# A change to a kernel

A Trainium2 kernel in Tile for eight cores. Each change is traced through the code before it is run; then its result is given, and at the end why.

## The inputs

From the reference program:

~~~python
D_MODEL = 1024
BATCH = 1
SEQ = 256
DEPTH = 2
HEAD_DIM = 64
HEADS_A = 8
HEADS_B = 8
HEADS_C = 8
WIDTH = HEADS_A * HEAD_DIM
N_BRANCH = 3
ROPE_DIM = HEAD_DIM // 4
ROPE_THETA = 500000.0
MOBA_BLOCK = 256
MOBA_TOPK = 3
MOBA_Q_CHUNK = 32
IDX_HEADS = 8
IDX_DIM = 64
DSA_TOPK_MAX = 256
Q_BLOCK = 128
RMS_EPS = 1e-6
SECTION_SIZES = (
    WIDTH, WIDTH, WIDTH, WIDTH,
    WIDTH, WIDTH, WIDTH, WIDTH,
    WIDTH, WIDTH, WIDTH, WIDTH,
    IDX_HEADS * IDX_DIM, IDX_DIM, IDX_HEADS,
    HEADS_C,
    N_BRANCH * D_MODEL,
)
D_IN = sum(SECTION_SIZES)
SPLIT_POINTS = tuple(int(v) for v in np.cumsum(SECTION_SIZES)[:-1])
kernel_name = "hybrid_moba_dsa_fox_gated_trunk"
_drawn_inputs = setup_float32
def setup_float32(seed: int = 0) -> dict:
    key = jax.random.key(0)
    ks = jax.random.split(key, 8)
    x = jax.random.normal(ks[0], (BATCH, SEQ, D_MODEL), jnp.float32)
    norm_gain = 1.0 + 0.05 * jax.random.normal(ks[1], (DEPTH, D_MODEL), jnp.float32)
    w_in = jax.random.normal(ks[2], (DEPTH, D_MODEL, D_IN), jnp.float32) * D_MODEL ** -0.5
    forget_bias = 3.0 + 0.5 * jax.random.normal(ks[3], (DEPTH, HEADS_C), jnp.float32)
    w_branch = jax.random.normal(ks[4], (DEPTH, N_BRANCH, WIDTH, D_MODEL), jnp.float32) * WIDTH ** -0.5
    w_out = jax.random.normal(ks[5], (DEPTH, D_MODEL, D_MODEL), jnp.float32) * (0.5 * D_MODEL ** -0.5)
    final_gain = 1.0 + 0.05 * jax.random.normal(ks[6], (D_MODEL,), jnp.float32)
    return {"x": x, "norm_gain": norm_gain, "w_in": w_in, "forget_bias": forget_bias,
            "w_branch": w_branch, "w_out": w_out, "final_gain": final_gain}
def setup_float32(seed=0):
    import zlib
    import numpy as np
    out = dict(_drawn_inputs(seed))
    spreads = {}
    factors = {'norm_gain': 4.025}
    for name, (base, spread) in spreads.items():
        noise = np.random.default_rng([zlib.crc32(name.encode()), seed]).standard_normal(out[name].shape)
        drawn = base * np.exp(spread * noise) if base else spread * noise
        out[name] = __import__('jax').numpy.asarray(drawn.astype(out[name].dtype))
    for name, factor in factors.items():
        out[name] = (out[name] * factor).astype(out[name].dtype)
    return out
def setup_inputs():
    return {k: jnp.asarray(v).astype(jnp.bfloat16) for k, v in setup_float32(0).items()}
~~~

## The kernel

This version passes the check below. Parts that the changes do not touch are left out, as marked.

~~~python
import math
import numpy as np
import ml_dtypes
import concourse.bass as bass
import concourse.tile as tile
from concourse import mybir
from concourse.masks import make_identity
F32 = mybir.dt.float32
BF = mybir.dt.bfloat16
F16 = mybir.dt.float16
ALU = mybir.AluOpType
ACT = mybir.ActivationFunctionType
AX = mybir.AxisListType
NEG = -1.0e30
MARK = -3.0e38
EPS = 1e-6
def input_shard_spec():
    c8 = ("core_a", "core_b", "hbm")
    return {
        "w_branch": (None, None, None, c8),
        "w_out": (None, None, c8),
        "forget_bias": (None, c8),
        "final_gain": (c8,),
    }
def _tables():
# ... lines 26 to 29 left out
    C = np.ones((64, 256), np.float32)
    S = np.zeros((64, 256), np.float32)
# ... lines 32 to 44 left out
    Z = np.zeros((128, 144), np.float32)
# ... lines 46 to 56 left out
def kernel(tc, ins, outs):
    with tc.manual_schedule():
        _kernel(tc, ins, outs)
def _kernel(tc, ins, outs):
    nc = tc.nc
    out = outs[0]
    V, A, PE, G = nc.vector, nc.scalar, nc.tensor, nc.gpsimd
# ... lines 64 to 72 left out
    RS = 0.125 ** 0.5
    from contextlib import ExitStack
    from itertools import chain
    with ExitStack() as es:
# ... lines 77 to 79 left out
        tmp = es.enter_context(tc.sbuf_pool(name="tmp", bufs=3))
        pj = es.enter_context(tc.psum_pool(name="ps", bufs=2))
        pa = es.enter_context(tc.psum_pool(name="pa", bufs=4))
        pn = es.enter_context(tc.psum_pool(name="ps2", bufs=2))
        g16 = cst.tile([8, 128], BF, name="g16")
        nc.scalar.dma_start(out=g16[:], in_=ins["norm_gain"][0].rearrange("(k p) -> k p", p=128))
        eye = cst.tile([128, 128], BF, name="eye")
        make_identity(nc, eye[:])
        xn = sb.tile([128, 2, 1024], BF, name="xn")
        for j in range(2):
            nc.sync.dma_start(out=xn[:, j, :], in_=x_in[128 * j:128 * j + 128, :])
        fc = cst.tile([128, 273], F32, name="fc")
        bfc = cst.tile([128, 8, 128], BF, name="bfc")
        I1, I2 = bfc[:, 0, :], bfc[:, 0:2, :].rearrange("p a b -> p (a b)")
        BQ, BT = bfc[:, 2, :], bfc[:, 3, :]
        TRI = bfc[:, 4, :]
        TRIF = bfc[:, 4:6, :].rearrange("p a b -> p (a b)")
        FUL = bfc[:, 5, :]
        NEGI = bfc[:, 6, :]
        PERM = bfc[:, 7, :]
        I32, ONE1 = fc[:, 0:128], fc[:, 272:273]
        rope = cst.tile([128, 512], F32, name="rope")
# ... lines 102 to 105 left out
        KI, WI, FI, MG = 6656, 6720, 6728, 6736
        WT, WN, WM, WB, WO = [], [], [], [], []
        own = {}
        def weights(l):
            WT.append(wp.tile([128, 8, 4, 128], BF, name=f"wt{l}"))
            WN.append(wp.tile([128, 8, 386], BF, name=f"wn{l}"))
            WM.append(wp.tile([128, 8, 3, 128], BF, name=f"wm{l}"))
            WB.append(wp.tile([128, 3, 4, 128], BF, name=f"wb{l}"))
            WO.append(wp.tile([128, 8, 128], BF, name=f"wo{l}"))
# ... lines 115 to 118 left out
        def load(dst, src, gate=False):
            if gate:
                G.memset(dst if len(dst.shape) == 2 else dst[:, 0], 0.0)
            nc.sync.dma_start(out=dst, in_=src)
        def sect(l, off, n, dyn=True):
            W = w_in[l].rearrange("(k p) c -> p k c", p=128)
            return W[:, :, bass.ds(pid * n + off, n)] if dyn else W[:, :, off:off + n]
        def load_a(l, gate=False):
            load(WT[l][:, :, 0, 0:64], sect(l, offs["qi"], 64), gate)
            if l:
                load(WT[l][:, :, 0, 64:128], sect(l, KI, 64, False))
        def load_c(l, gate=False):
            load(WT[l][:, :, 1, 0:64], sect(l, offs["qC"], 64), gate)
            load(WT[l][:, :, 1, 64:128], sect(l, offs["kC"], 64))
        def load_wf(l):
            with nc.allow_non_contiguous_dma("two columns"):
                load(WN[l][:, :, 192:193], sect(l, WI, 1))
                load(WN[l][:, :, 193:194], sect(l, FI, 1))
        def load_qk(l, t, gate=False):
            for h, c in enumerate("AB"):
                load(WT[l][:, :, 2 + t, 64 * h:64 * h + 64], sect(l, offs["qk"[t] + c], 64), gate and h == 0)
        def load_vg(l, lo, hi, gate=False):
            for n in range(lo, hi):
                c = 64 * n + 2 * (n // 3)
                load(WN[l][:, :, c:c + 64], sect(l, offs["vg"[n // 3] + "ABC"[n % 3]], 64), gate and n == lo)
        def load_m(l, n, gate=False):
            load(WM[l][:, :, n, :], sect(l, MG + 1024 * n, 128), gate)
        def load_b(l, gate=False):
            load(WB[l][:], w_br[l].rearrange("n (p a) c -> p n a c", a=4), gate)
        def load_o(l, gate=False):
            load(WO[l][:], w_o[l].rearrange("(k p) c -> p k c", p=128), gate)
# ... lines 150 to 158 left out
        own["fb"] = cst.tile([128, 2], BF, name="fb")
        with nc.allow_non_contiguous_dma("tiny"):
            load(own["fb"][:], ins["forget_bias"].rearrange("l o -> o l").to_broadcast([128, 2]))
        own["cz"] = cst.tile([80, 256], F32, name="cz")
# ... lines 163 to 166 left out
        def load_small():
            own["xo"] = sb.tile([128, 2, 128], BF, name="xo")
            load(own["xo"][:], x_in[:, bass.ds(pid * 128, 128)].rearrange("(j p) d -> p j d", p=128))
            with nc.allow_non_contiguous_dma("tiny"):
                own["g1"] = cst.tile([128, 1], BF, name="g1")
                load(own["g1"][:], ins["norm_gain"][1:2, bass.ds(pid * 128, 128)].rearrange("o p -> p o"))
                own["fg"] = cst.tile([128, 128], BF, name="fg")
                load(own["fg"][:], ins["final_gain"].rearrange("(o p) -> o p", o=1).to_broadcast([128, 128]))
        D = {}
        shared = []
        def dst(name, shape, dt):
            D[name] = sb.tile(shape, dt, name="d_" + name)
            shared.append(D[name][:])
        for l in range(2):
            dst(f"qi{l}", [128, 2, 2, 8, 16], F16)
            dst(f"w{l}", [128, 2], F32)
            dst(f"mk{l}", [128, 3, 128], BF)
            for n in "ACB":
                dst(f"o{n}{l}", [128, 8 if l == 0 else 4, 256], F16)
        for j in range(2):
            for n in ("mg0", "ml0", "mg1", "fx"):
                dst(f"{n}{j}", [128, 8, 128], F16)
            D[f"fs{j}"] = sb.tile([128, 9], F32, name=f"d_fs{j}")
            shared.append(D[f"fs{j}"][:, 0:8])
        dst("xh", [128, 8, 256], F16)
        dst("xl", [128, 8, 256], F16)
        dst("ss", [8, 256], F32)
        nsem = len(shared) + 2
        with tc.collective(replica_groups=groups, shared_outs=shared, sems=nsem) as cc:
            sems = dict(zip([*D.keys(), "xh1", "xl1"], cc.sems))
            def send(name, src, half=None, **kw):
                d = D[name][:, 0:8] if name[:2] == "fs" else D[name][:] if half is None else D[name][:, :, 128 * half:128 * half + 128]
                sem = sems[name + "1" if half else name]
                inc = cc.remote_dma_broadcast_einops(d, src, remote_sem=sem, **kw)
                cc.wait_inc(sem, inc, acquire=[d])
            mhalf = cst.tile([128, 2], F32, name="mhalf")
            G.memset(mhalf[:], -0.5)
            thr = cst.tile([80, 1], F32, name="thr")
# ... lines 205 to 207 left out
            hb = cst.tile([48, 64], F32, name="hb")
            G.memset(hb[:], 0.0)
            VHs = []
            for l in range(2):
                VH = sb.tile([128, 2, 3, 65], F16, name=f"VH{l}")
                G.memset(VH[:, :, :, 64:65], 1.0)
                VHs.append(VH)
            I16 = cst.tile([128, 128], F16, name="I16")
            G.tensor_copy(I16[:], eye[:])
            wz = cst.tile([128, 256], BF, name="wz")
            V.memset(wz[:], 0.0)
            wa = cst.tile([1, 8], F32, name="wa")
            V.memset(wa[:], 0.0)
            A.activation(wa[:], wa[:], ACT.Exp)
            def warm(p, n):
                for _ in range(n):
                    PE.matmul(p[:], wz[:, 128:256], wz[:, 0:p.shape[1]], start=True, stop=True, skip_group_check=True)
            XH = sb.tile([128, 8, 256], BF, name="XH0")
            XL = sb.tile([128, 8, 256], BF, name="XL0")
            ss = sb.tile([128, 2], F32, name="ss0")
            p_a0 = pj.tile([128, 256], F32, name="pj", tag="pj")
            warm(p_a0, 11)
            mm = lambda o, lt, rr, st=False, sp=False: PE.matmul(o, lt, rr, start=st, stop=sp, skip_group_check=True)
            H = [slice(128 * j, 128 * j + 128) for j in range(2)]
            gp = pn.tile([128, 8], BF, name="pn", tag="pn")
            PE.transpose(gp[:], g16[:], eye[0:8, 0:8])
            gTf = cst.tile([128, 8], F32, name="gTf")
            A.activation(gTf[:], gp[:], ACT.Copy)
            junk = tmp.tile([128, 1024], BF, name="junk", bufs=2)
            V.scalar_tensor_tensor(junk[:], xn[:, 0, :], 1.0, xn[:, 0, :], ALU.mult, ALU.mult, accum_out=ss[:, 0:1])
            p_b0 = pj.tile([128, 256], F32, name="pj", tag="pj")
            for k in range(8 + 3):
                if k < 8:
                    pt = pa.tile([128, 256], BF, name="at", tag="at")
                    for j in range(2):
                        PE.transpose(pt[:, H[j]], xn[:, j, 128 * k:128 * k + 128], eye[:])
                    A.activation(XH[:, k, :], pt[:], ACT.Copy, scale=gTf[:, k:k + 1])
                    V.scalar_tensor_tensor(XL[:, k, :], pt[:], gTf[:, k:k + 1], XH[:, k, :], ALU.mult, ALU.subtract)
                if k == 3:
                    warm(p_a0, 7)
# ... lines 248 to 252 left out
            junk = tmp.tile([128, 1024], BF, name="junk", bufs=2)
            A.activation(junk[:], xn[:, 1, :], ACT.Square, accum_out=ss[:, 1:2])
            def norm_r(l, ss_ap):
                ms = sb.tile([128, 2], F32, name=f"ms{l}")
                if l == 1:
                    A.activation(ms[:], ss_ap, ACT.Copy, scale=1.0 / 1024, bias=EPS)
                else:
                    G.tensor_scalar(ms[:], ss_ap, 1.0 / 1024, EPS, ALU.mult, ALU.add)
                r = sb.tile([128, 2], F32, name=f"r{l}")
                G.tensor_tensor(r[:], ms[:], mhalf[:], ALU.pow)
                return r
            fbf = cst.tile([128, 2], F32, name="fbf")
            for l in range(2):
                hp = l == 0
                wt, wn, wm, wb, wo = WT[l], WN[l], WM[l], WB[l], WO[l]
                if l == 1:
                    XH, XL = D["xh"], D["xl"]
                VH = VHs[l]
                def proj_t(t, two, mid=None, p=None, half=8):
                    p = p or pj.tile([128, 256], F32, name="pj", tag="pj")
                    X = (XH, XL) if two else (XH,)
                    w = wt[:, :, t, :] if t < 4 else wm[:, :, t - 4, :]
                    n = 8 * len(X)
                    for i in range(n):
                        if i == half and mid:
                            mid()
                        mm(p[:], w[:, i % 8, :], X[i // 8][:, i % 8, :], i == 0, i == n - 1)
                    return p
                st = {}
                def sums():
                    sp = pn.tile([128, 2], F32, name="pn", tag="pn")
                    for j in range(2):
                        PE.matmul(sp[:, j:j + 1], D["ss"][:, 128 * j:128 * j + 128], ONE1[0:8], start=True, stop=True)
                    st["r"] = norm_r(1, sp[:])
                r = None
                sh = tmp.tile([128, 256], F32, name="sh", tag="sh")
                u = tmp.tile([128, 256], F32, name="u", tag="u")
                rb = sb.tile([128, 256], F32, name=f"rb{l}")
                rh = sb.tile([128, 2], F32, name=f"rh{l}")
                rk = sb.tile([80, 128], F32, name=f"rk{l}")
                Cr = sb.tile([128, 256], F32, name=f"Cr{l}")
                Sr = sb.tile([128, 256], F32, name=f"Sr{l}")
                TA = sb.tile([128, 2, 256], F16, name=f"TA{l}")
                TC = sb.tile([64, 2, 2, 256], F16, name=f"TC{l}")
                TQ = sb.tile([128, 2, 256], F16, name=f"TQ{l}")
                TK = sb.tile([128, 2, 256], F16, name=f"TK{l}")
                uc = tmp.tile([64, 2, 256], F32, name="uc", tag="uc", bufs=1)
                wf = sb.tile([128, 2], F32, name=f"wf{l}")
                z = sb.tile([128, 2], F32, name=f"z{l}")
                az = sb.tile([128, 2], F32, name=f"az{l}")
                lf = sb.tile([128, 2], F32, name=f"lf{l}")
                lh = sb.tile([128, 2, 2], F16, name=f"lh{l}")
                rw = sb.tile([128, 2, 256], F32, name=f"rw{l}")
                wk = [sb.tile([80, 128], F32, name=f"wk{l}{i}") for i in range(3)]
                VL = sb.tile([128, 2, 3, 64], F16, name=f"VL{l}") if hp else None
                sg = sb.tile([128, 2, 3, 64], F32, name=f"sg{l}")
                qd, wd = D[f"qi{l}"], D[f"w{l}"]
                cz1 = own["cz"][:, 128:256]
                def spread_r():
                    rbp = pn.tile([128, 256], F32, name="pn", tag="pn")
                    for j in range(2):
                        PE.matmul(rbp[:, 128 * j:128 * j + 128], r[:, j:j + 1].to_broadcast([128, 128]), I32, start=True, stop=True)
                    return rbp
                def rope_a(p, lo=0):
# ... lines 317 to 321 left out
                    E = G if c.stop < 256 else V
# ... lines 323 to 329 left out
                def tables(rbp):
                    A.activation(rb[:], rbp[:], ACT.Copy, scale=RS)
                    if not hp:
                        G.tensor_copy(rk[:], rb[0:80, 0:128])
# ... lines 334 to 344 left out
                def qk_c(p):
                    for h in range(2):
                        V.tensor_tensor(uc[:, h, :] if hp else TC[:, 0, h], p[64 * h:64 * h + 64], rb[64 * h:64 * h + 64], ALU.mult)
                    if hp:
                        A.activation(TC[:, 0], uc[:], ACT.Copy)
                def send_w(cols):
                    for j in range(2):
                        if not (hp and j == 0):
                            V.tensor_copy(wf[:, j:j + 1], cols[j][:, 0:1])
                    send(f"w{l}", wf[:], rearrange="R (S p) j -> S (R p) j")
                def forget(cols):
                    if l == 0:
                        V.tensor_copy(fbf[:], own["fb"][:])
                    for j in range(2 if l == 0 else 0):
                        V.tensor_scalar(z[:, j:j + 1], cols[j][:, 1:2], r[:, j:j + 1], fbf[:, l:l + 1], ALU.mult, ALU.add)
                    A.activation(az[:], z[:], ACT.Abs)
                    A.activation(az[:], az[:], ACT.Exp, scale=-1.0)
                    A.activation(az[:], az[:], ACT.Ln, bias=1.0)
                def forget_end():
                    V.scalar_tensor_tensor(lf[:], z[:], 0.0, az[:], ALU.min, ALU.subtract)
                    yield
                    V.tensor_copy(lh[:, 0], lf[:])
                    yield
                    V.tensor_tensor(lh[:, 1], lf[:], lh[:, 0], ALU.subtract)
                    yield
                def roped(p, th):
                    sh = tmp.tile([128, 256], F32, name="shp", tag="shp", bufs=2)
                    pc = tmp.tile([128, 256], F32, name="pc", tag="pc", bufs=2)
                    V.stream_shuffle(sh[:], p[:], swap)
                    A.activation(pc[:], p[:], ACT.Copy)
                    G.tensor_tensor(pc[:], pc[:], Cr[:], ALU.mult)
                    yield
                    V.tensor_tensor(sh[:], sh[:], Sr[:], ALU.mult)
                    G.tensor_tensor(pc[:], pc[:], sh[:], ALU.add)
                    A.activation(th[:, 0, :], pc[:], ACT.Copy)
                    if hp:
                        G.tensor_tensor(th[:, 1, :], pc[:], th[:, 0, :], ALU.subtract)
                    yield
                def roped_pe(p, th):
                    pc = tmp.tile([128, 256], F16, name="pch", tag="pch", bufs=2)
                    A.activation(pc[:], p[:], ACT.Copy)
                    yield
                    rot = pa.tile([128, 256], F32, name="at", tag="at")
                    mm(rot[:], PERM, pc[:], True, True)
                    sh = tmp.tile([128, 256], F32, name="shp", tag="shp", bufs=2)
                    A.activation(sh[:], rot[:], ACT.Copy)
                    G.tensor_tensor(th[:, 1, :], pc[:], Cr[:], ALU.mult)
                    G.tensor_tensor(sh[:], sh[:], Sr[:], ALU.mult)
                    G.tensor_tensor(th[:, 0, :], th[:, 1, :], sh[:], ALU.add)
                    yield
                def idx():
                    for j in (1, 0):
                        n = 128 * (j + 1)
                        p = pa.tile([128, 256], F32, name="at", tag="at")
                        for i, (a, b) in enumerate([(0, 0), (0, 1), (1, 0)]):
                            PE.matmul(p[:, 0:n], qd[64:128, a, j, :, :].rearrange("q r p -> q (r p)"), TA[64:128, b, 0:n], start=i == 0, stop=i == 2)
                        V.tensor_scalar(rw[:, j, 0:n], p[:, 0:n], 0.0, wd[:, j:j + 1], ALU.max, ALU.mult)
                def sel():
                    isc = pa.tile([80, 128], F32, name="at", tag="at")
                    mm(isc[:], I1[0:80, 0:80], own["czb"][:], True)
                    for b, (j, ko) in enumerate([(1, 0), (1, 128), (0, 0)]):
                        mm(isc[:], fc[:, 128 + 64 - 32 * b:128 + 144 - 32 * b], rw[:, j, ko:ko + 128], False, b == 2)
                    V.tensor_tensor(wk[0][:], isc[:], rk[:], ALU.mult)
                def natural(p, j, lo, hi, mid=None, at=4):
                    X = (XH, XL) if hp else (XH,)
                    n = 8 * len(X)
                    for i in range(n):
                        if i == at and mid:
                            mid()
                        mm(p[:, 0:hi - lo], X[i // 8][:, i % 8, 128 * j:128 * j + 128], wn[:, i % 8, lo:hi], i == 0, i == n - 1)
                def values(p, j, hi=True, lo=True):
                    pv = p[:, 0:192].rearrange("t (n d) -> t n d", n=3)
                    if hi:
                        A.activation(VH[:, j, :, 0:64], pv, ACT.Copy, scale=r[:, j:j + 1])
                    if hp and lo:
                        V.scalar_tensor_tensor(VL[:, j], pv, r[:, j:j + 1], VH[:, j, :, 0:64], ALU.mult, ALU.subtract)
                def silu(g, j):
                    th = tmp.tile([128, 192], F32, name="thg", tag="thg")
                    gr = tmp.tile([128, 192], F32, name="gr", tag="gr")
                    A.activation(th[:], g, ACT.Tanh, scale=rh[:, j:j + 1])
                    A.activation(gr[:], g, ACT.Copy, scale=rh[:, j:j + 1])
                    if hp:
                        G.tensor_scalar(th[:], th[:], 1.0, None, ALU.add)
                    elif j == 0:
                        A.activation(th[:], th[:], ACT.Copy, bias=1.0)
                    else:
                        return lambda: V.scalar_tensor_tensor(sg[:, j].rearrange("t n d -> t (n d)"), th[:], 1.0, gr[:], ALU.add, ALU.mult)
                    mul = lambda: G.tensor_tensor(sg[:, j].rearrange("t n d -> t (n d)"), th[:], gr[:], ALU.mult)
                    if hp or j == 0:
                        mul()
                    return mul
                m64 = sb.tile([80, 64], F32, name=f"m64{l}")
                plan = {}
                def topk():
                    cur = 0
                    for step in range(15):
                        m8 = m64[:, 8 * (step // 2):8 * (step // 2) + 8]
                        if step % 2 == 0:
                            V.max(out=m8, in_=wk[cur][:])
                        else:
                            nx = 1 if cur != 1 else 2
                            V.match_replace(out=wk[nx][:], in_to_replace=m8, in_values=wk[cur][:], imm_value=MARK)
                            cur = nx
                        next(plan.get(step, iter(())), None)
                        yield
                tk = topk()
                MK = D[f"mk{l}"]
                class Head:
                    def __init__(s, n, Q, K, b):
                        s.n, s.Q, s.K, s.b, s.e, s.h = n, Q, K, b, b + 64, "ABC".index(n)
                    def scores(s):
                        Q, K, b, e, n = s.Q, s.K, s.b, s.e, s.n
                        pool = (pn, "pn") if hp else (pj, "pj")
                        new = lambda: pool[0].tile([128, 384], F32, name=pool[1], tag=pool[1]) if n == "B" else pa.tile([128, 384], F32, name="at", tag="at")
                        S = s.S = new()
                        parts = [(0, 0), (0, 1), (1, 0)] if hp else [(0, 0)]
                        if n != "B":
                            mm(S[:, 0:128], I1, BQ, True)
                            mm(S[:, 256:384], I1, BQ)
                        if n == "C":
                            for h in range(2):
                                l0 = lh[:, h, 0:1].to_broadcast([128, 128])
                                l1 = lh[:, h, 1:2].to_broadcast([128, 128])
                                mm(S[:, 0:128], l0, TRI)
                                mm(S[:, 128:384], l0, TRIF)
                                mm(S[:, 256:384], l1, TRI)
                        for a, c in parts if n != "B" else parts[:1]:
                            mm(S[:, 0:128], Q[b:e, c, 0:128], K[b:e, a, 0:128], n == "B" and (a, c) == (0, 0))
                            yield
                            mm(S[:, 128:384], Q[b:e, c, 128:256], K[b:e, a, 0:256])
                            yield
                        if n != "B":
                            return
                        T = s.T = new()
                        st = True
                        for a, c in parts:
                            mm(T[:, 0:256], K[b:e, a, 0:128], Q[b:e, c, 0:256], st)
                            yield
                            mm(T[:, 256:384], K[b:e, a, 128:256], Q[b:e, c, 128:256])
                            yield
                            st = False
                    def mask(s):
                        S, T = s.S, s.T
                        mm(S[:, 0:128], NEGI, MK[:, 2, :])
                        mm(S[:, 128:384], NEGI, MK[:, 0:2, :].rearrange("q b k -> q (b k)"), False, True)
                        mm(T[:, 0:128], MK[:, 2, :], NEGI)
                        mm(T[:, 128:256], MK[:, 0, :], NEGI)
                        mm(T[:, 256:384], MK[:, 1, :], NEGI)
                    def rowmax(s):
                        S = s.S
                        nm = tmp.tile([128, 2], BF, name="nm", tag="nm") if s.n == "B" else tmp.tile([128, 2], F32, name="nmf", tag="nmf")
                        s.nm = nm
                        with nc.allow_low_precision("row max in bf16"):
                            V.tensor_reduce(nm[:, 0:1], S[:, 0:128], AX.X, ALU.max, negate=True)
                            yield
                            V.tensor_reduce(nm[:, 1:2], S[:, 128:384], AX.X, ALU.max, negate=True)
                            yield
                    def rowmax_pieces(s):
                        s.nm = tmp.tile([128, 2], F32, name="nmf", tag="nmf")
                        pm = tmp.tile([128, 6], F32, name="pm", tag="pm", bufs=1)
                        for i in range(6):
                            V.tensor_reduce(pm[:, i:i + 1], s.S[:, 64 * i:64 * i + 64], AX.X, ALU.max)
                            yield
                        V.tensor_reduce(s.nm[:, 0:1], pm[:, 0:2], AX.X, ALU.max, negate=True)
                        V.tensor_reduce(s.nm[:, 1:2], pm[:, 2:6], AX.X, ALU.max, negate=True)
                        yield
                    def expo(s):
                        nm = s.nm
                        s.P = tmp.tile([128, 384], F16, name="P", tag="P")
                        if s.n != "B":
                            s.N = tmp.tile([128, 384], F16, name="N", tag="N")
                            A.activation(s.N[:, 0:128], s.S[:, 0:128], ACT.Exp, bias=nm[:, 0:1])
                            A.activation(s.N[:, 128:384], s.S[:, 128:384], ACT.Exp, bias=nm[:, 1:2])
                            return
                        T = s.T
                        mm(T[:, 0:128], nm[:, 0:1].to_broadcast([128, 128]), I1)
                        mm(T[:, 128:384], nm[:, 1:2].to_broadcast([128, 128]), I2, False, True)
                        A.activation(s.P[:], T[:], ACT.Exp)
                    def turn(s):
                        pt = pa.tile([128, 384], F16, name="at", tag="at")
                        for i in range(3):
                            PE.transpose(pt[:, 128 * i:128 * i + 128], s.N[:, 128 * i:128 * i + 128], I16[:])
                        A.activation(s.P[:], pt[:], ACT.Copy)
                    def pv(s, norm=True):
                        O = s.O = pa.tile([128, 2, 65], F32, name="at", tag="at")
                        P, head = s.P, s.h
                        prs = [(0, 0, 0), (1, 1, 0), (1, 2, 1)]
                        for i, (j, blk, ch) in enumerate(prs):
                            mm(O[:, j, :], P[:, 128 * blk:128 * blk + 128], VH[:, ch, head, :], i == 0, not hp and i == 2)
                        if hp:
                            for i, (j, blk, ch) in enumerate(prs):
                                mm(O[:, j, 0:64], P[:, 128 * blk:128 * blk + 128], VL[:, ch, head, :], False, i == 2)
                        if norm:
                            s.norm()
                    def norm(s):
                        O, head = s.O, s.h
                        rc = tmp.tile([128, 2], F32, name="rc", tag="rc")
                        V.reciprocal(rc[:], O[:, :, 64])
                        w = 128 if hp else 64
                        t16 = s.t16 = tmp.tile([128, 2, w], F16, name="t16", tag="t16")
                        tgt = tmp.tile([128, 2, 64], F32, name="t32", tag="t32") if hp else t16
                        for j in range(2):
                            V.scalar_tensor_tensor(tgt[:, j, 0:64].rearrange("t (a p) -> t p a", a=4), O[:, j, 0:64].rearrange("t (p a) -> t p a", a=4), rc[:, j:j + 1],
                                                   sg[:, j, head, :].rearrange("t (p a) -> t p a", a=4), ALU.mult, ALU.mult)
                        if hp:
                            if s.n == "B":
                                V.tensor_copy(t16[:, :, 0:64], tgt[:])
                                V.tensor_tensor(t16[:, :, 64:128], tgt[:], t16[:, :, 0:64], ALU.subtract)
                            else:
                                A.activation(t16[:, :, 0:64], tgt[:], ACT.Copy)
                                G.tensor_tensor(t16[:, :, 64:128], tgt[:], t16[:, :, 0:64], ALU.subtract)
                    def out(s):
                        w = 128 if hp else 64
                        pt = pa.tile([w, 256], F16, name="at", tag="at")
                        for j in range(2):
                            PE.transpose(pt[:, 128 * j:128 * j + 128], s.t16[:, j, :], I16[:])
                        ot = tmp.tile([w, 256], F16, name="ot", tag="ot")
                        A.activation(ot[:], pt[:], ACT.Copy)
                        send(f"o{s.n}{l}", ot[:], repeat="R (j p) f -> S (R p) j f", sizes=dict(j=w // 16))
                HA, HB, HC = Head("A", TQ, TK, 0), Head("B", TQ, TK, 64), Head("C", TC[:, :, 0, :], TC[:, :, 1, :], 0)
                def now(g):
                    for _ in g:
                        pass
                def run(*heads):
                    heads = list(heads)
                    while heads:
                        for h in list(heads):
                            if next(h, True):
                                heads.remove(h)
                gated = {}
                def branch(n, merge=True):
                    d = D[f"o{n}{l}"]
                    y = pn.tile([128, 256], F32, name="pn", tag="pn") if hp else pj.tile([128, 256], F32, name="pj", tag="pj")
                    nk = 8 if hp else 4
                    for k in range(nk):
                        mm(y[:], wb[:, "ABC".index(n), k % 4, :], d[:, k, :], k == 0, k == nk - 1)
                    if not merge:
                        return y
                    g = tmp.tile([128, 256], F32, name="gy", tag="gy")
                    V.scalar_tensor_tensor(g[:], gated[n][:], 1.0, y[:], ALU.add, ALU.mult)
                    return g
                def gate(n, mid=None, raw=True):
                    p = proj_t(4 + "ABC".index(n), hp, mid)
                    if raw:
                        gate_raw(n, p)
                    return p
                def gate_raw(n, p):
                    raw = tmp.tile([128, 256], F32, name="raw", tag="raw")
                    if n == "B":
                        V.tensor_tensor(raw[:], p[:], rb[:], ALU.mult)
                    else:
                        A.activation(raw[:], p[:], ACT.Copy)
                        G.tensor_tensor(raw[:], raw[:], rb[:], ALU.mult)
                    gated[n] = raw
                def gtanh(n):
                    A.activation(gated[n][:], gated[n][:], ACT.Tanh, scale=0.5 / RS)
                left = [(n, i) for n in "ACB" for i in range(16 if hp else 8)]
                gp = {}
                def pump(m):
                    for _ in range(m):
                        n, i = left.pop(0)
                        if i == 0:
                            gp[n] = pj.tile([128, 256], F32, name="pj", tag="pj") if hp else pn.tile([128, 256], F32, name="pn", tag="pn")
                        mm(gp[n][:], wm[:, i % 8, "ABC".index(n), :], (XH, XL)[i // 8][:, i % 8, :], i == 0, i == (15 if hp else 7))
                if hp:
                    r = norm_r(0, ss[:])
# ... lines 611 to 613 left out
                    qk_c(p_b0)
                    p_1 = proj_t(2, True)
                    gT1 = roped(p_1, TQ)
                    next(gT1)
                    p_2 = proj_t(3, True)
                    gT2 = roped(p_2, TK)
                    next(gT2)
                    V.tensor_tensor(TC[:, 1], uc[:], TC[:, 0], ALU.subtract)
                    pnat = [pn.tile([128, 194], F32, name="pn", tag="pn") for _ in range(2)]
                    cols = [p[:, 192:194] for p in pnat]
                    natural(pnat[0], 0, 0, 194)
                    values(pnat[0], 0, lo=False)
                    next(gT1)
                    natural(pnat[1], 1, 0, 194)
                    V.tensor_copy(wf[:, 0:1], cols[0][:, 0:1])
                    values(pnat[0], 0, hi=False)
                    send_w(cols)
                    load_m(0, 1, True)
                    load_b(0)
                    own["czb"] = cst.tile([80, 128], BF, name="czb")
# ... lines 634 to 639 left out
                    load_vg(1, 0, 1)
                    values(pnat[1], 1, lo=False)
                    forget(cols)
                    idx()
                    values(pnat[1], 1, hi=False)
                    next(gT2)
                    pg = [pj.tile([128, 192], F32, name="pj", tag="pj") for _ in range(2)]
                    natural(pg[0], 0, 194, 386)
                    sel()
                    natural(pg[1], 1, 194, 386)
                    silu(pg[0][:], 0)
                    silu(pg[1][:], 1)
                    fe = forget_end()
                    plan.update({0: fe, 1: fe, 2: fe})
                    for _ in range(3):
                        next(tk)
                    run(chain(HC.scores(), HA.scores()), HB.scores())
                    mc, ma = HC.rowmax(), HA.rowmax()
                    plan.update({7: mc, 8: mc, 10: ma, 11: ma})
                    for _ in range(6):
                        next(tk)
                    HC.expo()
                    pump(9)
                    HC.turn()
                    for _ in range(3):
                        next(tk)
                    HA.expo()
                    pump(5)
                    HC.pv(False)
                    pump(4)
                    HA.turn()
                    pump(4)
                    HA.pv(False)
                else:
                    pw = pn.tile([128, 2, 2], F32, name="pn", tag="pn")
                    cols = [pw[:, j, :] for j in range(2)]
                    p_a = [pj.tile([128, 128], F32, name="pj", tag="pj") for _ in range(2)]
                    warm(p_a[0], 4)
                    def narrow(j):
                        for i in range(16):
                            mm(pw[:, j, :], (XH, XL)[i // 8][:, i % 8, H[j]], wn[:, i % 8, 192:194], i == 0 and j == 0, i == 15)
# ... lines 681 to 688 left out
                    sp = pn.tile([128, 2], F32, name="pn", tag="pn")
                    for j in range(2):
                        PE.matmul(sp[:, j:j + 1], D["ss"][:, 128 * j:128 * j + 128], ONE1[0:8], start=True, stop=True)
                    r = norm_r(1, sp[:])
                    narrow(0)
                    narrow(1)
                    pt = pa.tile([128, 256], F32, name="at", tag="at")
                    for j in range(2):
                        PE.transpose(pt[:, H[j]], xo[:, H[j]], I32)
                    xt = sb.tile([128, 256], F32, name="xt")
                    A.activation(xt[:], pt[:], ACT.Copy)
                    xo = xt
                    rope_a(p_a[1], 128)
                    rbp = spread_r()
                    send_w(cols)
                    load_vg(1, 4, 6, True)
                    for n in (0, 2, 1):
                        load_m(1, n)
# ... lines 707 to 709 left out
                    for j in range(2):
                        A.activation(z[:, j:j + 1], cols[j][:, 1:2], ACT.Identity, scale=r[:, j:j + 1], bias=fbf[:, 1:2])
                    p_b = proj_t(1, False, mid=idx, half=4)
                    qk_c(p_b)
                    forget(cols)
                    p_1 = proj_t(2, False, mid=sel, half=1)
                    gT1 = roped_pe(p_1, TQ)
                    next(gT1)
                    p_2 = proj_t(3, False, mid=lambda: next(gT1), half=4)
                    fe = forget_end()
                    plan.update({0: fe, 1: fe, 2: fe})
                    for _ in range(5):
                        next(tk)
                    gT2 = roped_pe(p_2, TK)
                    next(gT2)
                    pnat = [pn.tile([128, 386], F32, name="pn", tag="pn") for _ in range(2)]
                    run(HC.scores())
                    now(gT2)
                    A.activation(wa[:], wa[:], ACT.Tanh)
                    natural(pnat[0], 0, 0, 386)
                    values(pnat[0], 0)
                    silu(pnat[0][:, 194:386], 0)
                    mx = HC.rowmax_pieces()
                    plan.update({i: mx for i in range(7, 14)})
                    for _ in range(9):
                        next(tk)
                    HC.expo()
                    natural(pnat[1], 1, 0, 386, lambda: run(HB.scores(), HA.scores()), 5)
                    values(pnat[1], 1)
                    silu_mul = silu(pnat[1][:, 194:386], 1)
                    HC.turn()
                    pump(4)
                for _ in tk:
                    pass
                V.tensor_copy(hb[0:16], m64[32:48, ::-1])
                V.tensor_copy(hb[32:48], m64[0:16, ::-1])
                V.tensor_copy(thr[64:80], m64[64:80, 63:64])
                V.tensor_tensor(hb[:], hb[:], m64[0:48], ALU.max)
                V.tensor_reduce(thr[0:48], hb[:], AX.X, ALU.min)
                mk = sb.tile([80, 128], BF, name=f"mk{l}")
                V.scalar_tensor_tensor(mk[:], wk[0][:], thr[:], cz1, ALU.is_lt, ALU.max)
                for b in range(3):
                    inc = cc.remote_dma_broadcast_einops(MK[:, b, :], mk[32 * b:32 * b + 16, :], remote_sem=sems[f"mk{l}"], repeat="R p f -> S (R p) f")
                cc.wait_inc(sems[f"mk{l}"], 3 * inc, acquire=[MK[:]])
                if l == 0:
                    load_qk(1, 0, True)
                def gates_seen():
                    seen = tmp.tile([128, 2], F32, name="seen", tag="seen")
                    V.tensor_copy(seen[:], sg[:, :, 0, 0])
                if hp:
                    gates_seen()
                    HC.norm()
                    HA.norm()
                    gate_raw("A", gp["A"])
                    pump(4)
                    HB.mask()
                    now(HB.rowmax())
                    pump(2)
                    HC.out()
                    pump(3)
                    HB.expo()
                    HA.out()
                    pump(3)
                    gate_raw("C", gp["C"])
                    HB.pv()
                    pump(11)
                    HB.out()
                    load_qk(1, 1, True)
                    pump(3)
                    gate_raw("B", gp["B"])
                    gtanh("C")
                    gtanh("A")
                    gtanh("B")
                    gc = branch("C")
                else:
                    now(HA.rowmax())
                    HA.expo()
                    silu_mul()
                    HB.mask()
                    now(HB.rowmax())
                    gates_seen()
                    pump(1)
                    HC.pv()
                    pump(3)
                    HB.expo()
                    gate_raw("A", gp["A"])
                    HA.turn()
                    pump(2)
                    HB.pv()
                    HC.out()
                    HA.pv()
                    pump(3)
                    HB.out()
                    gtanh("A")
                    pump(3)
                    gate_raw("C", gp["C"])
                    HA.out()
                    gtanh("C")
                    pump(5)
                    gc = branch("C")
                    pump(3)
                    gate_raw("B", gp["B"])
                    gtanh("B")
                nk = 8 if hp else 4
                def half(n, j):
                    y = pa.tile([128, 128], F32, name="at", tag="at")
                    for k in range(nk):
                        mm(y[:], wb[:, "ABC".index(n), k % 4, :], D[f"o{n}{l}"][:, k, H[j]], k == 0, k == nk - 1)
                    return y
                def add_a(j):
                    ga = tmp.tile([128, 128], F32, name="gya", tag="gya")
                    V.scalar_tensor_tensor(ga[:], gated["A"][:, H[j]], 1.0, ya[j][:], ALU.add, ALU.mult)
                    V.tensor_tensor(gc[:, H[j]], gc[:, H[j]], ga[:], ALU.add)
# ... lines 823 to 827 left out
                for j in range(2):
                    g = tmp.tile([128, 128], F32, name="gyb", tag="gyb")
                    m16 = sb.tile([128, 2 if hp else 1, 128], F16, name=f"m16{l}{j}")
                    V.scalar_tensor_tensor(g[:], gated["B"][:, H[j]], 1.0, yb[j][:], ALU.add, ALU.mult)
# ... lines 832 to 837 left out
                if hp:
                    xo = sb.tile([128, 256], F32, name="xo0")
                    pt = pa.tile([128, 256], BF, name="at", tag="at")
                    for j in range(2):
                        PE.transpose(pt[:, 128 * j:128 * j + 128], own["xo"][:, j, :], I1)
                    A.activation(xo[:], pt[:], ACT.Copy)
                    g1f = cst.tile([128, 1], F32, name="g1f")
                    V.tensor_copy(g1f[:], own["g1"][:])
                    s1 = sb.tile([1, 256], F32, name="s1")
                nh = 2 if hp else 1
                y = [pa.tile([128, 128], F32, name="at", tag="at") for _ in range(2)]
                warm(y[0], 22)
                xn1 = sb.tile([128, 256], F32, name=f"xo{l + 1}")
# ... lines 851 to 854 left out
                sq = [sb.tile([128, 128], F32, name=f"sq{l}{j}") for j in range(2)]
                xs = [sb.tile([128, 3 - nh, 128] if l else [128, 2, 128], F16, name=f"xs{l}{j}") for j in range(2)]
                for j in range(2):
# ... lines 858 to 864 left out
                    else:
                        V.tensor_tensor(xs[j][:, 0, :], xn1[:, H[j]], own["fg"][:], ALU.mult)
                        s2 = sb.tile([128, 1], F32, name=f"s2{j}")
# ... lines 868 to 871 left out
                def tail_sum(j, sq=sq):
                    sp = pn.tile([1, 128], F32, name="pn", tag="pn")
                    PE.matmul(sp[:], ONE1, sq[j][:], start=True, stop=True)
                    A.activation(s1[:, H[j]], sp[:], ACT.Copy)
                    if j == 1:
                        send("ss", s1[:], repeat="R p f -> S (R p) f")
                        load_vg(1, 1, 4, True)
        res = sb.tile([128, 2, 1024], BF, name="res")
        rv = res[:].rearrange("p j (r e) -> p j r e", r=8)
        ov = out[0].rearrange("(j p) d -> p j d", p=128)
        rf = [sb.tile([128, 1], F32, name=f"rf{j}") for j in range(2)]
# ... lines 883 to 885 left out
        for j in range(2):
            fx = D[f"fx{j}"]
            V.tensor_scalar_mul(rv[:, j, 0:6], fx[:, 0:6], rf[j][:])
            A.activation(rv[:, j, 6:8], fx[:, 6:8], ACT.Copy, scale=rf[j][:])
            if j == 0:
                nc.sync.dma_start(out=ov[:, 0, :], in_=res[:, 0, :])
# ... lines 892 to 895 left out
~~~

## The check

Each version is built for the chip and then run in the instruction-level simulator with its race detector on. The run must end, and the outputs must be finite and agree with the reference within bounds. A version can fail by a data race, a semaphore race, a deadlock, NaN or inf, wrong values, a read of memory that it has not written, or a refusal by the build. The simulator fills memory that was never written with NaN and refuses most reads of bytes that still belong to an earlier tile. Tile gives a tile its slot at its first write; tiles of one tag take their slots in the order in which the code first writes them, while other ready work may be reordered; a deadlock over slots is found when the kernel is built. The race detector takes semaphore waits and drains, with what follows from them, as order. Queue order serves between TensorE's matmuls and transposes, except in the row-tile case below; on another engine it does not order a compute instruction's write after an earlier compute instruction's read, whatever the distance. It also counts as data races, when nothing orders them, two engines on one PSUM bank and 32-partition quadrant, reads included; two matmuls from different row tiles of one tiling mode into one bank and quadrant; and two Pool instructions in which different Q7 cores both read or both write the same 16 partitions, the cores being counted from each operand's start partition. A wait on an engine's compute instruction covers its earlier compute instructions. Most reads of SBUF or PSUM bytes last written under another tensor's name are refused, padding included.

## Change 1, to the kernel above

~~~diff
--- before.py
+++ after.py
@@ -452,22 +452,23 @@
                 class Head:
                     def __init__(s, n, Q, K, b):
                         s.n, s.Q, s.K, s.b, s.e, s.h = n, Q, K, b, b + 64, "ABC".index(n)
-                    def scores(s):
-                        Q, K, b, e, n = s.Q, s.K, s.b, s.e, s.n
-                        pool = (pn, "pn") if hp else (pj, "pj")
-                        new = lambda: pool[0].tile([128, 384], F32, name=pool[1], tag=pool[1]) if n == "B" else pa.tile([128, 384], F32, name="at", tag="at")
-                        S = s.S = new()
-                        parts = [(0, 0), (0, 1), (1, 0)] if hp else [(0, 0)]
-                        if n != "B":
-                            mm(S[:, 0:128], I1, BQ, True)
-                            mm(S[:, 256:384], I1, BQ)
-                        if n == "C":
+                    def bias(s):
+                        S = s.S = pa.tile([128, 384], F32, name="at", tag="at")
+                        mm(S[:, 0:128], I1, BQ, True)
+                        mm(S[:, 256:384], I1, BQ)
+                        if s.n == "C":
                             for h in range(2):
                                 l0 = lh[:, h, 0:1].to_broadcast([128, 128])
                                 l1 = lh[:, h, 1:2].to_broadcast([128, 128])
                                 mm(S[:, 0:128], l0, TRI)
                                 mm(S[:, 128:384], l0, TRIF)
                                 mm(S[:, 256:384], l1, TRI)
+                    def scores(s):
+                        Q, K, b, e, n = s.Q, s.K, s.b, s.e, s.n
+                        pool = (pn, "pn") if hp else (pj, "pj")
+                        new = lambda: pool[0].tile([128, 384], F32, name=pool[1], tag=pool[1])
+                        S = s.S = new() if n == "B" else s.S
+                        parts = [(0, 0), (0, 1), (1, 0)] if hp else [(0, 0)]
                         for a, c in parts if n != "B" else parts[:1]:
                             mm(S[:, 0:128], Q[b:e, c, 0:128], K[b:e, a, 0:128], n == "B" and (a, c) == (0, 0))
                             yield
@@ -520,11 +521,15 @@
                         mm(T[:, 0:128], nm[:, 0:1].to_broadcast([128, 128]), I1)
                         mm(T[:, 128:384], nm[:, 1:2].to_broadcast([128, 128]), I2, False, True)
                         A.activation(s.P[:], T[:], ACT.Exp)
+                    def turn_pe(s):
+                        s.pt = pa.tile([128, 384], F16, name="at", tag="at")
+                        for i in range(3):
+                            PE.transpose(s.pt[:, 128 * i:128 * i + 128], s.N[:, 128 * i:128 * i + 128], I16[:])
+                    def turn_act(s):
+                        A.activation(s.P[:], s.pt[:], ACT.Copy)
                     def turn(s):
-                        pt = pa.tile([128, 384], F16, name="at", tag="at")
-                        for i in range(3):
-                            PE.transpose(pt[:, 128 * i:128 * i + 128], s.N[:, 128 * i:128 * i + 128], I16[:])
-                        A.activation(s.P[:], pt[:], ACT.Copy)
+                        s.turn_pe()
+                        s.turn_act()
                     def pv(s, norm=True):
                         O = s.O = pa.tile([128, 2, 65], F32, name="at", tag="at")
                         P, head = s.P, s.h
@@ -653,6 +658,8 @@
                     plan.update({0: fe, 1: fe, 2: fe})
                     for _ in range(3):
                         next(tk)
+                    HA.bias()
+                    HC.bias()
                     run(chain(HC.scores(), HA.scores()), HB.scores())
                     mc, ma = HC.rowmax(), HA.rowmax()
                     plan.update({7: mc, 8: mc, 10: ma, 11: ma})
@@ -723,6 +730,8 @@
                     gT2 = roped_pe(p_2, TK)
                     next(gT2)
                     pnat = [pn.tile([128, 386], F32, name="pn", tag="pn") for _ in range(2)]
+                    HA.bias()
+                    HC.bias()
                     run(HC.scores())
                     now(gT2)
                     A.activation(wa[:], wa[:], ACT.Tanh)
@@ -736,7 +745,6 @@
                     HC.expo()
                     natural(pnat[1], 1, 0, 386, lambda: run(HB.scores(), HA.scores()), 5)
                     values(pnat[1], 1)
-                    silu_mul = silu(pnat[1][:, 194:386], 1)
                     HC.turn()
                     pump(4)
                 for _ in tk:
@@ -755,7 +763,8 @@
                     load_qk(1, 0, True)
                 def gates_seen():
                     seen = tmp.tile([128, 2], F32, name="seen", tag="seen")
-                    V.tensor_copy(seen[:], sg[:, :, 0, 0])
+                    nj = 2 if hp else 1
+                    V.tensor_copy(seen[:, 0:nj], sg[:, 0:nj, 0, 0])
                 if hp:
                     gates_seen()
                     HC.norm()
@@ -784,24 +793,25 @@
                 else:
                     now(HA.rowmax())
                     HA.expo()
-                    silu_mul()
+                    silu_mul = silu(pnat[1][:, 194:386], 1)
                     HB.mask()
                     now(HB.rowmax())
                     gates_seen()
-                    pump(1)
+                    silu_mul()
                     HC.pv()
+                    HA.turn_pe()
+                    pump(2)
+                    HB.expo()
+                    HA.turn_act()
                     pump(3)
-                    HB.expo()
                     gate_raw("A", gp["A"])
-                    HA.turn()
-                    pump(2)
                     HB.pv()
                     HC.out()
                     HA.pv()
                     pump(3)
                     HB.out()
                     gtanh("A")
-                    pump(3)
+                    pump(4)
                     gate_raw("C", gp["C"])
                     HA.out()
                     gtanh("C")
~~~

### Trace

1. Diff, hunk by hunk.
 - `scores` loses its head: `bias(s)` takes the `pa` tile `S` [128,384] and issues the BQ and (for C) `lh` matmuls. `scores` allocates only for "B".
 - `turn` splits into `turn_pe` (new `s.pt` in `pa`, three transposes) and `turn_act` (copy to `s.P`).
 - Layer 0: `HA.bias(); HC.bias()` stand before the `run`.
 - Layer 1: the same pair stands before `run(HC.scores())`.
 - Layer 1: `silu(pnat[1]...)` leaves its place before `HC.turn()`.
 - `gates_seen` copies `nj` columns, 2 in layer 0 and 1 in layer 1.
 - Layer 1 tail: `silu` comes after `HA.expo()`, `silu_mul()` after `gates_seen()`; `HA.turn_pe()` before `HB.expo()`, `HA.turn_act()` after; pump counts change.

2. `bias`, operands and bits. `mm(S[:, 0:128], I1, BQ, True)` clears the written-bits of its bank in all four quadrants; 384 fp32 are 1536 bytes, one bank. `mm(S[:, 256:384], I1, BQ)` then overwrites. For C, `mm(S[:, 128:384], l0, TRIF)` overwrites 128:256 and adds in 256:384. For A, 128:256 keeps clear bits until `scores` writes `S[:, 128:384]`, which overwrites there and adds in 256:384. Could the gap between bias and scores let another start flag clear those bits? The Trainium skill's PSUM page confines a clear to the bank of the output, and the tile owns its bank until `expo` reads it. Sums stay the same.

3. Does `lh` exist when `HC.bias` runs? Layer 0: `plan.update({0: fe, 1: fe, 2: fe})` and three `next(tk)` run steps 0, 1, 2: `lf`, `lh[:, 0]`, `lh[:, 1]`. All three are issued before `HC.bias()`. Layer 1: five `next(tk)` run before `gT2` is even made. Both halves are written before they are read.

4. `scores`: `S = s.S = new() if n == "B" else s.S` binds the tile from `bias` for A and C. Each `scores()` of A and C has one `bias()` before it: layer 0 by the adjacent lines; layer 1 has `HA.bias()` before the `mid` lambda runs `HA.scores()`. `Head` objects are rebuilt per layer, so no stale `s.S`. Start flags for A and C in `scores` are False, since `n == "B" and ...` fails, as needed.

5. `pa` slots in layer 0, four of them, by first write: idx p (a), idx p (b), isc (c), HA.S (d), HC.S (a), HC.pt (b), HC.O (c), then HA.pt, HA.O, HC.out pt, HA.out pt, HB.O, HB.out pt from the free pool. HC.S waits for the `rw` read of the idx tile, issued earlier. HA.pt needs a free slot: `HA.expo()` is written before `HA.turn()` and HA.pt needs `s.N` from it anyway. HA.O needs a free slot: `HC.turn()`, whose copy reads HC.pt, is earlier. HA.out pt and HB.out pt need free slots: `HC.norm()` and `HA.norm()` both precede. No wait points forward.

6. `pa` slots in layer 1, counted over the printed tiles: xt's pt 0, idx 1 and 2, isc 3, rot1 0, HA.S 1, HC.S 2, rot2 3, HC.pt 0, HC.O 3, HA.pt 2, HB.O 0, then HC.out pt, HA.O, HB.out pt, HA.out pt from the free pool. Is there a cycle in HC.O needing a slot while HA.S is held? HA.S is released by the two Exp of `HA.expo()`, which wait for `now(HA.rowmax())`, whose input is `HA.scores()` inside `natural(pnat[1])`. On TensorE that is before `HB.mask` and `HC.pv`; on ACT only `values`, `HC.turn`'s copy and older work stand ahead; on Vector the rest of `tk` and the mask. None of these needs HC.O. HA.pt waits for `HC.expo()`, long issued. HB.O needs a free slot: rot2's read in `now(gT2)` and HC.pt's in `HC.turn()` are both earlier. HA.O waits for `HC.norm`, issued with `HC.pv`. HB.out pt waits for `turn_act`, HA.out pt for HB's norm, both earlier. Lines 681-688 and 707-709 are left out and untouched; any tile there only shifts the numbering before this stretch.

7. `pn` in layer 1, two slots: pnat[0] s0, pnat[1] s1, gp A s0, gp C s1, gp B s0. pnat[1] is now held until the moved `silu`. Its readers are `values` and the two ACT lines `A.activation(th[:], g, ...)`, `A.activation(gr[:], g, ...)`; the returned lambda reads only SBUF `th` and `gr`. gp A needs only pnat[0], read by `silu(pnat[0]...)` earlier.
 Pump trace: 4 gives A0-A3; 2 gives A4, A5; 3 gives A6, A7, C0. So gp C is first written before `gate_raw("A")`. Could TensorE wait there for something behind it? C0 waits for the silu reads, which stand on ACT after `HA.expo` and before HB's Exp; those reads need only pnat[1] and `rh`. It closes. gp A and gp C lie in different banks, so the ACT read in `gate_raw("A")` meets no write.

8. Remaining pump counts: after 9, `gate_raw("A")` finds all 8 of A. Then 3 gives C1-C3, 4 gives C4-C7, total 16 at `gate_raw("C")`. Then 5 gives B0-B4 (gp B takes s0, released by `gate_raw("A")`), 3 gives B5-B7, total 24 = 3 × 8. The list is exhausted exactly before `gate_raw("B")`.

9. `HB.expo` ahead of `turn_act`. ACT order: HA Exp, silu's two, HB Exp, HA copy. HB Exp waits for the T matmuls, which follow on TensorE: `HB.mask`, `HC.pv`, three transposes, pump(2). `HC.pv` needs HC.P and `VH`, both from earlier ACT work; the transposes need HA.N and a free slot 2. The T matmuls need `nm` from `HB.rowmax`, on Vector after `HA.rowmax`. `silu_mul()` on Vector waits for ACT's `th` and `gr`, ahead of HB Exp. No instruction there needs `turn_act`, whose first consumer is `HA.pv()`, later. The `P` tag's first writes go C, B, A over three buffers, each previous holder being a finished layer 0 tile.

10. Gates. `silu` with `hp` False and j = 1 reaches the `return lambda`, so `silu_mul` is callable and nothing has written `sg[:, 1]` before it. `gates_seen` at that point reads `sg[:, 0:1, 0, 0]`, shape [128,1], into `seen[:, 0:1]`, same shape. Column j = 0 was written by `mul()` on GpSimd inside `silu(..., 0)`. Unwritten `seen[:, 1]` is read by nobody. `HC.pv()` runs `norm`, which reads `sg[:, j]` for both j, after `silu_mul()`; the write to `sg[:, 1]` follows no earlier read in that layer, so no write-after-read pair arises. In layer 0, nj = 2, and both silu calls multiply at once.
 The read of `sg[:, 1]` in `norm` follows a Vector write to it: the Trainium skill says a Vector read-after-write needs a semaphore, and Tile traces it as a dependency of the tile.

11. Row tiles: HA and HC contract over partitions 0:64, HB over 64:128, in separate banks; the bias matmuls contract over 128 in the same bank as before. The idx tiles used rows 64:128 in slots that HA.S and HC.S inherit, but a Vector read of `rw`'s input lies between, so two row tiles never have writes in flight in one bank.

12. Weighing. Semaphores of the exchanges, loads and shapes are untouched, and arithmetic order per bank is kept. The riskiest new access is C0 of gp C in the bank of pnat[1], closed by `silu_mul = silu(pnat[1][:, 194:386], 1)` standing before that pump on every queue concerned. The next is `gates_seen` against the late `sg[:, 1]`, closed by `nj`. No fault stands, so the forecast is a pass, with residual doubt in the left-out lines.

Verdict before the run: it passes the check (chance of passing: 90 in 100).

### Result

The version passed the check.

## Why change 1 passed

A near version read memory that it had not written, or went out of bounds:

~~~text
concourse.bass_interp.WorkerFailure: Worker process crashed during simulation: 1 (exit code 1), 2 (exit code 1), 5 (exit code 1), 6 (exit code 1), 7 (exit code 1), 8 (exit code 1)
Worker 1 raised RuntimeError: Attempt to read data for sbuf tensor sg1_962 (id: 162) accessed memory that's partially uninitialized
(The other workers' errors are in this exception's `raised`, and on stderr.)
~~~

From that version to this one:

~~~diff
--- before.py
+++ after.py
@@ -764,5 +764,6 @@
                 def gates_seen():
                     seen = tmp.tile([128, 2], F32, name="seen", tag="seen")
-                    V.tensor_copy(seen[:], sg[:, :, 0, 0])
+                    nj = 2 if hp else 1
+                    V.tensor_copy(seen[:, 0:nj], sg[:, 0:nj, 0, 0])
                 if hp:
                     gates_seen()
@@ -803,6 +804,6 @@
                     HB.expo()
                     HA.turn_act()
+                    pump(3)
                     gate_raw("A", gp["A"])
-                    pump(3)
                     HB.pv()
                     HC.out()
~~~

The place most open to breaking is `sg[:, 1]` in layer 1. The change moves `silu(pnat[1][:, 194:386], 1)` behind `HA.expo()` and calls `silu_mul()` only after `gates_seen()`. With `hp` False and j = 1, `silu` returns the lambda, so until `silu_mul()` runs only `sg[:, 0]` holds data, written by `mul()` on GpSimd.

`nj = 2 if hp else 1` with `sg[:, 0:nj, 0, 0]` keeps the early read to j = 0. `norm` inside `HC.pv()` then reads both j after `silu_mul()`, and Tile tracks that dependency. Layer 0 multiplies both halves at once, so nj = 2 is safe there.

The near version read `sg[:, :, 0, 0]`, which includes the unwritten j = 1. The message names the tensor `sg1_962` as "partially uninitialized", which fits half of the layer 1 tile being written. It names no instruction, but of the two readers of `sg` in the printed code `norm` runs after `silu_mul()`, which leaves the copy in `gates_seen`. Of the two places where the versions differ, only the `nj` lines touch `sg`. The rule is the check's: memory never written may as a rule not be read.

The other delicate point is the bank that `gp["C"]` takes over from `pnat[1]`: the two reads in the moved `silu` come before the pump that starts C. By count, `gate_raw("A")` follows 4 + 2 + 3 = 9 pumped matmuls, which include all 8 of A. In the near version it followed only 4 + 2 = 6, so it would have read A before its last two matmuls; that is a second fault, of values, which the message does not report.

On a chip. No chip run of this version is shown, and a pass in the simulator leaves that open.

The trace in hindsight. The forecast was right. Step 10 decided it, finding that `nj` keeps the unwritten half out of the read; steps 7 and 8 closed the slot and pump counts.

Step 9: "both from earlier ACT work" is false of `VH`, whose column 64 comes from `G.memset(VH[:, :, :, 64:65], 1.0)`; the order still holds, since that memset is set-up work.

Step 11: "in slots that HA.S and HC.S inherit" holds in layer 1 only. In layer 0, by step 5's own numbering, only HC.S takes an idx slot (a); HA.S takes d.

Step 6 numbers slots across left-out lines. The pass settles that the build found no slot deadlock there and the simulator no bank conflict.

To carry over. When a multiply that fills part of a tile is postponed, check every earlier read of the whole tile, including small ordering copies such as `gates_seen`, and see that each reads only the columns already written.
